# A change to a kernel

A Trainium2 kernel in Tile. Each change is traced through the code before it is run; then its result is given, and at the end why.

## The inputs

From the reference program:

~~~python
D_MODEL = 1024
BATCH = 1
SEQ = 512
DEPTH = 2
GRID_W = 64
CTX_LEN = 256
N_EVEN = (DEPTH + 1) // 2
N_ODD = DEPTH // 2
N_HEADS = 8
Q_LORA = 384
KV_LORA = 256
NOPE_DIM = 64
ROPE_DIM = 32
QK_DIM = NOPE_DIM + ROPE_DIM
V_DIM = 64
ROPE_THETA = 10000.0
Q_BLOCK = 128
CONV_CH = 512
CONV_W = 31
A_IN = Q_LORA + KV_LORA + ROPE_DIM + 2 * CONV_CH
MIX_WIDTH = N_HEADS * V_DIM + CONV_CH
SG_DIM = 2 * D_MODEL
CHUNK = 128
SG_GROUPS = 8
SG_CH = SG_DIM // SG_GROUPS
N_GROUPS = 4
EXPERTS_PER_GROUP = 8
N_EXPERTS = N_GROUPS * EXPERTS_PER_GROUP
TOP_K = 2
D_EXPERT = 256
kernel_name = "hybrid_mla_conformer_gmlp_hmoe_dit"
~~~

The reference program's inputs, by name, type and shape:

~~~text
x: float32 [1, 512, 1024]
c: float32 [1, 1024]
ctx: float32 [1, 256, 1024]
c_ctx: float32 [1024]
w_ada: float32 [2, 1024, 6144]
b_ada: float32 [2, 6144]
norm1_g: float32 [2, 1024]
norm2_g: float32 [2, 1024]
a_w_in: float32 [1, 1024, 1696]
a_q_norm_g: float32 [1, 384]
a_w_uq: float32 [1, 384, 768]
a_kv_norm_g: float32 [1, 256]
a_w_ukv: float32 [1, 256, 1024]
a_q_g: float32 [1, 96]
a_k_g: float32 [1, 96]
b_w_dw: float32 [1, 31, 512]
b_b_dw: float32 [1, 512]
b_ln_g: float32 [1, 512]
b_ln_b: float32 [1, 512]
ab_w_out: float32 [1, 1024, 1024]
c_w_in: float32 [1, 1024, 4096]
c_b_in: float32 [1, 4096]
c_ln_g: float32 [1, 2048]
c_ln_b: float32 [1, 2048]
c_w_s: float32 [1, 8, 128, 128]
c_b_s: float32 [1, 8, 128]
c_w_out: float32 [1, 2048, 1024]
moe_w_group: float32 [2, 1024, 4]
moe_b_group: float32 [2, 4]
moe_w_router: float32 [2, 4, 1024, 8]
moe_b_router: float32 [2, 4, 8]
moe_w_gate: float32 [2, 32, 1024, 256]
moe_w_up: float32 [2, 32, 1024, 256]
moe_w_down: float32 [2, 32, 256, 1024]
~~~

## The kernel

This version passes the check below. Parts that the changes do not touch are left out, as marked.

~~~python
import math
import numpy as np
from contextlib import ExitStack, contextmanager
import concourse.bass as bass
import concourse.tile as tile
from concourse import mybir
F32 = mybir.dt.float32
F32R = mybir.dt.float32r
BF16 = mybir.dt.bfloat16
I32 = mybir.dt.int32
AF = mybir.ActivationFunctionType
OP = mybir.AluOpType
AX = mybir.AxisListType
PSUM = bass.MemoryType.PSUM
DRAM = bass.MemoryType.DRAM
P = 128
D = 1024
NT = 4
BIG = 3.0e38
SLOT = 64
# ... lines 21 to 24 left out
def row_bc(ap, n):
    return bass.AP(tensor=ap.tensor, offset=ap.offset, ap=[[0, P], [1, n]])
class K:
    pass
class Later:
    def __init__(self):
        self.q, self.bg, self.rate, self.credit = [], [], 1.0, 0.0
# ... lines 32 to 35 left out
    def tick(self):
        for e in self.q:
            e[0] -= 1
        due = [e for e in self.q if e[0] <= 0]
        self.q = [e for e in self.q if e[0] > 0]
        for e in due:
# ... lines 42 to 56 left out
def rsqrt(k, dst, src, shape, tag):
    nc = k.nc
    y = k.small.tile(shape, F32, name="rs_y", tag="rsy" + tag)
    a = k.small.tile(shape, F32, name="rs_a", tag="rsa" + tag)
    yi = y.bitcast(I32)
    nc.vector.tensor_scalar(yi, src.bitcast(I32), 1, None, op0=OP.arith_shift_right)
    nc.vector.tensor_scalar(yi, yi, -1.0, float(0x5F3759DF), op0=OP.mult, op1=OP.add)
    for it in range(3):
        nc.vector.tensor_tensor(a, y, y, op=OP.mult)
        nc.vector.scalar_tensor_tensor(a, a, -0.5, src, op0=OP.mult, op1=OP.mult)
        nc.vector.scalar_tensor_tensor(dst if it == 2 else y, a, 1.5, y, op0=OP.add, op1=OP.mult)
def rms(k, dst, ss, width, shape, tag):
    nc = k.nc
    m = k.small.tile(shape, F32, name="rm_m", tag="rmm" + tag, bufs=2)
    y = k.small.tile(shape, F32, name="rm_y", tag="rmy" + tag, bufs=2)
    a = k.small.tile(shape, F32, name="rm_a", tag="rma" + tag, bufs=2)
    nc.scalar.activation(y, ss, AF.Sqrt, bias=k.eps6, scale=1.0 / width)
    nc.vector.tensor_scalar(m, ss, 1.0 / width, EPS, op0=OP.mult, op1=OP.add)
    nc.vector.reciprocal(y, y)
    nc.vector.tensor_tensor(a, y, y, op=OP.mult)
    nc.vector.scalar_tensor_tensor(a, a, -0.5, m, op0=OP.mult, op1=OP.mult)
    nc.vector.scalar_tensor_tensor(dst, a, 1.5, y, op0=OP.add, op1=OP.mult)
def logits_of(k, rows, wr, pl, c0):
    nc = k.nc
    t = k.work.tile([P, 4, P], F32, name="h2T", tag="w2", bufs=NW2)
    ps = bank(k, "ps_t")
    for c in range(4):
        nc.tensor.transpose(ps[:, c * P:(c + 1) * P], rows[:, c * P:(c + 1) * P], k.ident)
    nc.scalar.copy(t.rearrange("p a b -> p (a b)"), ps)
# ... lines 86 to 93 stand in the diff
        self.er = k.small.tile([P, 2, NT], F32, name="er", tag="er")
    def tile(self, i):
        k, v, sm = self.k, self.k.nc.vector, self.k.small
        g, e = self.lg[:, i, 0:4], self.lg[:, i, 4:36]
        mx, er = self.mx, self.er
        r4 = k.rio[:, 28:32]
        t4 = sm.tile([P, 4], F32, name="t4", tag="rt4", bufs=2)
        gr = sm.tile([P, 1], F32, name="gr", tag="rgr", bufs=2)
        t = sm.tile([P, 32], F32, name="t32", tag="rt32", bufs=2)
        em = sm.tile([P, 32], F32, name="em", tag="rem", bufs=2)
        v.tensor_reduce(mx[:, 0, i:i + 1], g, axis=AX.X, op=OP.max)
        v.scalar_tensor_tensor(t4, g, mx[:, 0, i:i + 1], r4, op0=OP.is_ge, op1=OP.mult)
        v.tensor_reduce(gr, t4, axis=AX.X, op=OP.max)
        v.tensor_scalar(t4, r4, gr, -BIG, op0=OP.not_equal, op1=OP.mult)
        v.tensor_tensor(em.rearrange("p (g x) -> p g x", g=4), e.rearrange("p (g x) -> p g x", g=4),
                        t4[:, :, None].to_broadcast([P, 4, 8]), op=OP.add)
        for c in range(2):
            m, r = mx[:, 1 + c, i:i + 1], er[:, c, i:i + 1]
            v.tensor_reduce(m, em, axis=AX.X, op=OP.max)
            v.scalar_tensor_tensor(t, em, m, k.rio, op0=OP.is_ge, op1=OP.mult)
            v.tensor_reduce(r, t, axis=AX.X, op=OP.max)
            v.tensor_scalar(self.EL[:, c, i], k.rio, r, None, op0=OP.is_equal)
            if c == 0:
                v.scalar_tensor_tensor(em, self.EL[:, 0, i], -BIG, em, op0=OP.mult, op1=OP.add)
            v.tensor_scalar(self.EL[:, 2 + c, i], k.rio, r, None, op0=OP.is_lt)
        for q in range(2):
            v.tensor_tensor(self.Eb[:, i, 32 * q:32 * q + 32], self.EL[:, 2 * q, i], self.EL[:, 2 * q + 1, i], op=OP.add)
    def end(self, res):
        k = self.k
        nc, v, sm = k.nc, k.nc.vector, k.small
# ... lines 124 to 133 left out
        tmp = k.work.tile([P, 2, 8, 32], F32, name="tmp", tag="w2", bufs=NW2)
        v.tensor_tensor(tmp[:, 0].rearrange("p (c t) e -> p c t e", c=2), E,
                        rk[:, 0:128].rearrange("p (t e) -> p t e", e=32)[:, None].to_broadcast([P, 2, NT, 32]), op=OP.mult)
        v.tensor_reduce(ro[:, 0], tmp[:, 0], axis=AX.X, op=OP.add)
# ... lines 138 to 142 left out
        R = [k.work.tile([P, 4, P], BF16, name="R", tag="w2", bufs=NW2) for _ in range(2)]
        io = lambda n, w: k.iota_bf[:, None, 0:w].to_broadcast([P, n, w])
        for a in range(2):
            v.tensor_tensor(B0[:, :, :, a], E.rearrange("p c t (e x) -> p (c t) e x", e=2)[:, :, :, 0],
                            k.tok[:, a][:, :, None].to_broadcast([P, 8, 2]), op=OP.mult)
        v.tensor_copy(fb[:, 0], ro[:, 0])
        v.tensor_tensor(R0, io(8, 64), fb[:, 0][:, :, None].to_broadcast([P, 8, 64]), op=OP.is_equal)
# ... lines 150 to 153 left out
        pin(v.tensor_tensor(tmp[:, 1], E.rearrange("p c t e -> p (c t) e"), pc[:, 32:64][:, None, :].to_broadcast([P, 8, 32]), op=OP.mult))
        v.tensor_reduce(ro[:, 1], tmp[:, 1], axis=AX.X, op=OP.add)
        it = sm.tile([P, 6, 8], I32, name="it", tag="it")
# ... lines 157 to 159 left out
        v.tensor_scalar(it[:, 4], it[:, 3], 127, None, op0=OP.bitwise_and)
# ... lines 161 to 163 left out
        with nc.allow_low_precision(reason="whole numbers under 512"):
            v.tensor_reduce(res.g0, p0[:, 0:2], axis=AX.X, op=OP.add)
        v.tensor_tensor(B[:, 1], k.iota[:, 0:8][:, None, :].to_broadcast([P, 8, 8]), ft[:, 1][:, :, None].to_broadcast([P, 8, 8]), op=OP.is_equal)
        for a in range(2):
            v.tensor_tensor(B[:, a], B[:, 1], k.tok[:, a][:, :, None].to_broadcast([P, 8, 8]), op=OP.mult)
        for c in range(2):
            v.tensor_tensor(R[c], io(4, P), fb[:, 1, 4 * c:4 * c + 4][:, :, None].to_broadcast([P, 4, P]), op=OP.is_equal)
        for q in range(8):
            nc.tensor.matmul(pp[:, 0:16], R[q // 4][:, q % 4], B[:, :, q], start=(q == 0), stop=(q == 7))
        with nc.allow_low_precision(reason="whole numbers under 512"):
            v.tensor_reduce(res.gi, pp[:, 0:16].rearrange("p (a n) -> p n a", a=2), axis=AX.X, op=OP.add)
        pin(v.tensor_copy(it[:, 0], ro[:, 0]))
        v.tensor_scalar(it[:, 1], it[:, 0], 63, None, op0=OP.bitwise_and)
        v.tensor_scalar(it[:, 2], it[:, 0], 6, 5, op0=OP.arith_shift_right, op1=OP.logical_shift_left)
        v.scalar_tensor_tensor(ft[:, 2], ft[:, 4], SLOT - 1024.0, it[:, 1], op0=OP.add, op1=OP.max)
        v.scalar_tensor_tensor(ft[:, 3], it[:, 2], 32.0, self.er.rearrange("p c t -> p (c t)"), op0=OP.add, op1=OP.subtract)
        self.cc = sm.tile([P, 64], F32, name="cc", tag="cc")
        v.tensor_copy(self.cc, pc[:, 0:64])
        self.ft = ft
    def starts(self, res):
        k, cc = self.k, self.cc
        v = k.nc.vector
        cm = k.small.tile([P, 16], F32, name="cm", tag="cm")
        for r in range(8):
            v.tensor_scalar(res.start[:, r], cc[:, 32:64], float(SLOT * r), 1024.0 - SLOT, op0=OP.add, op1=OP.min)
        v.tensor_tensor(cm, cc[:, 0:16], cc[:, 16:32], op=OP.max)
        v.tensor_copy(res.cnt[:, 0, :], cm)
        res.most = k.work.tile([P, 1], I32, name="most", tag="most")
        v.tensor_reduce(res.most, cm, axis=AX.X, op=OP.max)
        v.tensor_scalar(cc[:, 0:32], cc[:, 0:32], float(SLOT), None, op0=OP.is_gt)
        v.scalar_tensor_tensor(res.cnt[:, 2, :], cc[:, 16:32], 2.0, cc[:, 0:16], op0=OP.mult, op1=OP.add)
        v.tensor_scalar(cc[:, 0:16], cm, 2.0 * SLOT, None, op0=OP.is_gt)
        v.scalar_tensor_tensor(res.cnt[:, 3, :], res.cnt[:, 2, :], 3.0, cc[:, 0:16], op0=OP.is_equal, op1=OP.max)
        v.tensor_scalar(cm, cm, float(SLOT - 1), None, op0=OP.add)
        v.tensor_copy(res.cnt[:, 1, :], cm)
        v.tensor_scalar(res.cnt[:, 1, :], res.cnt[:, 1, :], 6, None, op0=OP.arith_shift_right)
        d = k.small.tile([P, 2, 16], F32, name="d", tag="rd")
        v.tensor_scalar(d[:, 0], res.cnt[:, 2, :], 2.0, None, op0=OP.is_equal)
# ... lines 202 to 204 left out
    def weights(self, res):
        k, mx = self.k, self.mx
        nc, v, sm = k.nc, k.nc.vector, k.small
# ... lines 208 to 213 left out
        self.S = k.work.tile([P, 2, 4, P], F32, name="S", tag="S")
        self.C = [k.work.tile([P, 4, 2, 64], F32, name="C", tag=f"C{c}") for c in range(2)]
        v.tensor_tensor(ex, self.lg[:, :, 0:4], mx[:, 0][:, :, None].to_broadcast([P, NT, 4]), op=OP.subtract)
# ... lines 217 to 220 left out
        for c in range(2):
            v.tensor_tensor(self.S[:, c], i2, self.ft[:, 2, 4 * c:4 * c + 4][:, :, None].to_broadcast([P, 4, P]), op=OP.is_equal)
        v.tensor_reduce(den, ex, axis=AX.X, op=OP.add)
# ... lines 224 to 226 left out
        v.tensor_tensor(w[:, 1], w[:, 0], dl, op=OP.mult)
    def columns(self, r):
        k = self.k
        v = k.nc.vector
        b = lambda a: a[:, :, None].to_broadcast([P, 4, 64])
        f = self.ft[:, 3]
        if r:
            f = k.small.tile([P, 8], F32, name="fr", tag="fr")
            v.tensor_scalar(f, self.ft[:, 3], -32.0 * r, None, op0=OP.add)
        for c, C in enumerate(self.C):
# ... lines 237 to 243 stand in the diff
def pair(j):
    return 8 * (j % 2) + j // 2
class Stream:
    def __init__(self, k, l):
        self.k, self.l, self.n, self.t, self.more = k, l, 0, {}, -1
    def emit(self, n=1, done=None):
        k, l = self.k, self.l
        for _ in range(n):
            if self.n == 96:
                return
            p, j = divmod(self.n, 6)
            self.n += 1
            p = pair(p)
            e = p + 16 * (j % 2)
            shape = [P, 4, 512] if j < 4 else [P, 2, D]
            if self.more == done:
                self.more = (self.n - 1) // 6
                t = k.work.tile(shape, F32, name="w", tag="more")
            else:
                t = W(k, shape, "w")
            if j < 4:
                k.nc.sync.dma_start(t, k.w_gu[l, e, j // 2])
            else:
                k.nc.sync.dma_start(t, k.w_down[l, e])
            self.t[p, j] = t
# ... lines 269 to 272 left out
def moe_bufs(k):
    m = K()
    ps = [k.psum.tile([P, 512], F32, name=f"mps{i}", tag=f"mps{i}", bufs=1) for i in range(8)]
    m.pg, m.ph, m.py, m.po = ps[0], ps[1], ps[2:4], ps[4:8]
    m.xT = k.work.tile([P, 8, P], F32, name="xT", tag="xT")
    m.mix = k.work.tile([P, D], F32, name="mix", tag="mix")
    m.xr = m.mix[:, 0:512].rearrange("p (c s) -> p c s", c=8)
    m.sg, m.h = m.mix[:, 512:768], m.mix[:, 768:1024]
    m.row = [k.work.tile([P, D], F32, name=f"row{i}", tag=f"y{i}") for i in range(2)]
    m.g2 = k.work.tile([P, D], F32, name="g2", tag="g2")
    m.hT = m.sg.rearrange("p (f s) -> p f s", f=2)
    m.xs = [W(k, [P, 2, D], "xs") for _ in range(4)]
    m.ic = k.small.tile([P, 2], I32, name="ic", tag="ic")
    m.t4 = k.small.tile([P, NT], F32, name="t4", tag="t4")
    m.tw = k.small.tile([P, 2, 2], F32, name="tw", tag="tw")
# ... lines 288 to 302 left out
class Outs:
    def __init__(self, oh, y):
        self.oh, self.y = oh, y
        self.left = ()
    def where(self, k, m, tok):
        eng = k.nc.vector
        eng.tensor_scalar(m.t4, k.noff, tok, None, op0=OP.add)
        eng.tensor_tensor(self.oh.rearrange("p (i t) -> p i t", i=NT), k.iota[:, None, :].to_broadcast([P, NT, P]),
                                m.t4[:, :, None].to_broadcast([P, NT, P]), op=OP.is_equal)
    def add(self, k, m, X, tiles):
        for i in tiles:
            for n in range(2):
                self.add_half(k, m, X, i, n)
    def sum_half(self, k, po, i, n, start=True, stop=True):
        for y in self.y:
            k.nc.tensor.matmul(po, self.oh[:, i * P:i * P + P], y[:, 512 * n:512 * n + 512],
                               start=start and y is self.y[0], stop=stop and y is self.y[-1])
    def add_half(self, k, m, X, i, n, side=SIDE):
        c = slice(512 * n, 512 * n + 512)
        po = m.po[(2 * i + n) % 4]
        if (i, n) in self.left:
            m.one.sum_half(k, po, i, n, stop=False)
        self.sum_half(k, po, i, n, (i, n) not in self.left)
        if (i, n) in side:
            k.nc.scalar.copy(m.tmp, po)
            k.nc.gpsimd.tensor_tensor(X[i][:, c], X[i][:, c], m.tmp, op=OP.add)
            return
        k.nc.vector.tensor_tensor(X[i][:, c], X[i][:, c], po, op=OP.add)
def weigh(k, m, py, w, s, c, hi, lo):
    nc = k.nc
    nc.vector.scalar_tensor_tensor(py[s], py[s], w[s], m.g2[s, c], op0=OP.mult, op1=OP.mult)
    nc.scalar.copy(hi, py[s])
    return lambda: nc.vector.tensor_tensor(lo, py[s], hi.bitcast(F32), op=OP.subtract)
def down(k, m, st, p):
    nc = k.nc
    for n in range(2):
        for f in range(2):
            for h in range(2):
                nc.tensor.matmul(m.py[n][64 * h:64 * h + 64, :], m.hT[:, f, 64 * h:64 * h + 64],
                                 st.dn(p, h, f)[:, 512 * n:512 * n + 512], start=(f == 0), stop=(f == 1))
def weighed(k, m, w, tok):
    m.one.where(k, m, tok)
    parts = []
    for n in range(2):
        c = slice(512 * n, 512 * n + 512)
# ... lines 348 to 354 stand in the diff
        for q, s in enumerate((a, b)):
            nc.tensor.matmul(m.ph[s, 256:512], m.xr[:, c], st.gu(p, h, c)[:, 256 * q:256 * q + 256], start=(c == 0), stop=(c == 7))
    nc.scalar.activation(m.sg[a], m.ph[a, 256:512], AF.Silu)
    nc.vector.tensor_tensor(m.h[a], m.sg[a], m.ph[b, 256:512], op=OP.mult)
    fill(0)
    turn(k, m, 64)
    fill(1)
# ... lines 362 to 367 stand in the diff
        c = slice(512 * q, 512 * q + 512)
        parts.append(weigh(k, m, m.py[1], w, s, c, m.two.y[0][s, c], m.two.y[0][o, c]))
    for low in parts:
        low()
def experts(k, l, m, st, res, rt, h2d, X, ahead, done):
    nc, tc = k.nc, k.tc
    def count(row, p, most):
        return nc.values_load(res.cnt[0:1, row, p:p + 1], min_val=0, max_val=most,
                              skip_runtime_bounds_check_because="counts of at most 512 tokens")
    PE = mybir.EngineType.PE
    def ahead_of(label, row, p, most, limit):
        c = nc.values_load(res.cnt[0:1, row, p:p + 1], engines=(PE,), min_val=0, max_val=most,
                           skip_runtime_bounds_check_because="counts of at most 512 tokens")
        tc.mark_branch_hint_location(label, hint=c > limit, engines=(PE,))
    def window(x, at, act=False):
        e = mybir.EngineType
        o = nc.values_load(at, engines=(e.Activation if act else e.DVE,), min_val=0, max_val=1024 - SLOT,
                           skip_runtime_bounds_check_because="starts of at most 960")
        for c in range(4):
            (nc.scalar.copy if act else nc.vector.tensor_copy)(x[:, 2 * c:2 * c + 2], m.xs[c][:, :, bass.ds(o, SLOT)])
    def windows(j):
        p = pair(j)
        for h in range(2):
            window(m.xT[:, :, 64 * h:64 * h + 64], res.start[0:1, 0, p + 16 * h:p + 16 * h + 1], True)
    w = k.work.tile([P, 2, D], F32, name="rows", tag="more")
    a, b = m.row[::-1]
    stage = [w[:, 0], w[:, 1], a, b, m.g2, a, b, m.g2, a]
    def gather(n):
        nc.gpsimd.indirect_dma_start(out=stage[n], out_offset=None, in_=h2d[:, :],
                                     in_offset=bass.IndirectOffsetOnAxis(ap=res.g0 if n == 0 else res.gi[:, n - 1:n], axis=0))
    def rows(n):
# ... lines 399 to 401 left out
            for c in range(4):
                nc.tensor.transpose(ps[:, c * P:c * P + P], g[:, (4 * b + c) * P:(4 * b + c + 1) * P], k.ident)
            for c in range(4):
                f = 4 * b + c
                d = m.xT[:, f] if n == 0 else m.xs[f // 2][:, f % 2, (n - 1) * P:n * P]
                ab = k.a2c[:, f:f + 1], k.shc[:, f:f + 1]
                if b:
                    nc.vector.tensor_scalar(d, ps[:, c * P:c * P + P], *ab, op0=OP.mult, op1=OP.add)
                else:
                    nc.scalar.activation(d, ps[:, c * P:c * P + P], AF.Identity, scale=ab[0], bias=ab[1])
# ... lines 412 to 425 stand in the diff
            if q == "w":
                rt.weights(res)
                nc.scalar.activation(m.t4[:, 0:1], k.eps6, AF.Silu)
            elif q == "c":
                rt.columns(0)
            elif q == "s":
                rt.starts(res)
            else:
                rounds()
        if n == 1:
            st.emit(1, -1)
        if 5 <= n + 3 < 9 and n + 3 >= NG:
            gather(n + 3)
        for q in FIRST.get(n, ""):
# ... lines 440 to 442 left out
                act(k, m)
            elif q == "t":
                turn(k, m)
            elif q == "d":
                ahead_of(f"few{l}_0", 0, pair(0), 512, SLOT)
                down(k, m, st, pair(0))
            else:
                windows(1)
    row_tile(k, l, 5, [m.g2])
    with tc.If(nc.values_load(res.most[0:1], min_val=0, max_val=512, skip_runtime_bounds_check_because="counts of at most 512 tokens") > 2 * SLOT):
# ... lines 453 to 474 stand in the diff
        window(m.xr, res.second[0:1, p:p + 1], True)
# ... lines 476 to 481 stand in the diff
            with tc.If(count(2, p, 3) == 2) as other:
                again(k, m, st, p, 1, *one(1, p + 16), fill)
            with other.Else():
                again(k, m, st, p, 0, *one(1, p), fill)
        def others(before, after):
            with tc.If(count(2, p, 3) == 3):
                window(m.xr, res.start[0:1, 1, p + 16:p + 17])
                again(k, m, st, p, 1, *one(1, p + 16), before)
                after()
            with tc.If(count(0, p, 512) > 2 * SLOT):
                nr = count(1, p, 8)
                with tc.For_i(2, nr, 1) as r:
                    for h in range(2):
                        at = bass.ds(r * 32 + p + 16 * h, 1)
                        nc.vector.tensor_copy(m.ic[:, h:h + 1], res.start.rearrange("p r e -> p (r e)")[:, at])
                        nc.vector.tensor_copy(m.tw[:, h, 0:1], res.w.rearrange("p r e -> p (r e)")[:, at])
                        nc.vector.tensor_copy(m.tw[:, h, 1:2], res.tok.rearrange("p r e -> p (r e)")[:, at])
                    for h in range(2):
                        window(m.xr, m.ic[0:1, h:h + 1])
                        again(k, m, st, p, h, m.tw[:, h, 0:1], m.tw[:, h, 1:2], before)
                        after()
        two = lambda: m.two.add(k, m, X, range(4))
        few = tc.If(count(0, p, 512) <= SLOT, preferred_fallthrough_block=False, label=f"few{l}_{j}")
        with few as more:
            if not last:
                first(j + 1, m.one)
            elif l == 1:
                for n, i in ends:
                    m.one.add_half(k, m, X, i, n, ())
                    done(i, n)
        with more.Else():
            if not last:
                def fill(q):
                    for i, n in FILL[q]:
                        m.one.add_half(k, m, X, i, n)
                ahead_of(f"both{l}_{j}", 3, p, 1, 0)
                second(fill)
                both = tc.If(count(3, p, 1) <= 0, preferred_fallthrough_block=False, label=f"both{l}_{j}")
                with both as rest:
                    pass
                with rest.Else():
                    for i, n in LEFT:
                        m.one.add_half(k, m, X, i, n)
                    nc.vector.tensor_scalar(m.one.oh, m.one.oh, 0.0, None, op0=OP.mult)
                    others(lambda q: m.two.add(k, m, X, (2 * q, 2 * q + 1)), lambda: None)
                m.two.left = LEFT
                first(j + 1, m.two)
                m.two.left = ()
            elif l == 0:
                second(lambda q: None)
                two()
                with tc.If(count(3, p, 1) > 0):
                    others(lambda q: None, two)
            else:
                with tc.If(count(3, p, 1) > 0) as rare:
                    second(lambda q: None)
                    two()
                    others(lambda q: None, two)
                    for n, i in ends:
                        m.one.add_half(k, m, X, i, n, ())
                        done(i, n)
                with rare.Else():
                    ps = m.po + [m.pg, m.py[0], m.ph]
                    def sums(q):
                        for e in range(4 * q, min(7, 4 * q + 4)):
                            m.one.sum_half(k, ps[e], ends[e][1], ends[e][0], stop=False)
                    second(sums)
                    for e, (n, i) in enumerate(ends):
                        c = slice(512 * n, 512 * n + 512)
                        if e == 7:
                            m.one.sum_half(k, ps[0], i, n, stop=False)
                        m.two.sum_half(k, ps[e % 7], i, n, start=False)
                        nc.vector.tensor_tensor(X[i][:, c], X[i][:, c], ps[e % 7], op=OP.add)
                        done(i, n)
        st.emit(6, j)
        if j == 14:
            ahead()
    if l == 0:
        nc.scalar.activation(m.t4[:, 0:1], k.eps6, AF.Sqrt)
        done(lambda i, n: m.one.add_half(k, m, X, i, n, SIDE0))
def W(k, shape, name, dt=F32):
    return k.big.tile(shape, dt, name=name, tag="W")
# ... lines 564 to 571 left out
def split(k, hi, lo, src, eng=None, pin=None):
    for i in (k.nc.scalar.copy(hi, src), (eng or k.nc.vector).tensor_tensor(lo, src, hi.bitcast(F32), op=OP.subtract)):
        if pin:
            pin(i)
def ada(k, l, g):
    nc = k.nc
    ps = bank(k, "ps_ada")
    for c in range(8):
        w = W(k, [P, 2048], "wada")
# ... lines 581 to 583 left out
        if c == 7 - ROWAHEAD:
            br = k.work.tile([P, 512], F32, name="brow", tag="w2", bufs=NW2)
            b = k.b_ada[l:l + 1, 2048 * g:2048 * g + 2048]
            nc.sync.dma_start(br, bass.AP(tensor=b.tensor, offset=b.offset, ap=[[512, 4], [0, 32], [1, 512]]))
            if g != 1:
                h = slice(64, P) if g == 0 else slice(0, 64)
                nr = k.work.tile([P, 512], F32, name="nrow", tag="w2", bufs=NW2)
                b = (k.norm2 if g else k.norm1)[l:l + 1, :]
                nc.sync.dma_start(nr[h], bass.AP(tensor=b.tensor, offset=b.offset, ap=[[512, 2], [0, 32], [1, 512]]))
        if c < 7:
            yield
# ... lines 595 to 597 left out
    else:
        nc.vector.scalar_tensor_tensor(sb, ps, k.ones2[:, g // 2:g // 2 + 1], br, op0=OP.add, op1=OP.add)
# ... lines 600 to 602 left out
    if g:
        for _ in range(COLWAIT):
            yield
# ... lines 606 to 611 left out
def row_tile(k, l, part, ts):
    n = D // len(ts)
    for j, t in enumerate(ts):
        k.nc.gpsimd.dma_start(t, k.rowd[l][part:part + 1, n * j:n * j + n].to_broadcast([P, n]))
def norm_rows(k, X, root=True):
    nc = k.nc
    n = len(X)
    ss = k.small.tile([P, n], F32, name="ss", tag=f"ss{n}")
    for i in range(n):
        jk = k.work.tile([P, D], BF16, name="jk", tag="w2", bufs=NW2)
        nc.scalar.activation(jk, X[i], AF.Square, accum_out=ss[:, i:i + 1])
    rs = k.small.tile([P, n], F32, name="rs", tag=f"rs{n}")
    if root:
        rms(k, rs, ss, D, [P, n], f"n{n}")
    else:
        nc.vector.tensor_scalar(ss, ss, 1.0 / D, EPS, op0=OP.mult, op1=OP.add)
# ... lines 628 to 630 left out
class Parts:
    def __init__(self, k, nk, n, name):
        self.n, self.per = n, 2048 // n
        nt = -(-nk // self.per)
        self.t = [[W(k, [P, self.per, n], name + "hl"[q], F32R) for _ in range(nt)] for q in range(2)]
# ... lines 636 to 651 left out
def load_raw(k, src, n, name):
    raw = W(k, [P, 2048 // n, n], name)
    k.nc.sync.dma_start(raw[:, 0:src.shape[1]], src)
    return raw
def load_parts(k, src, nk, n, name, eng=None, pin=None, got=None):
    per = 2048 // n
    out = Parts(k, nk, n, name)
    for q in range(0, nk, per):
        m = min(per, nk - q)
        j = q // per
        raw = got or load_raw(k, src[j], n, name)
# ... lines 663 to 667 left out
def rope(k, out, src, tmp, i, h):
    nc = k.nc
    cs = k.cs[:, i, 0:32][:, None, :].to_broadcast([P, h, 32])
    nc.gpsimd.tensor_tensor(out, src, cs, op=OP.mult)
    for a in range(2):
        sn = k.cs[:, i, 32 + 16 * a:48 + 16 * a][:, None, :].to_broadcast([P, h, 16])
        nc.gpsimd.tensor_tensor(tmp[:, :, 16 * a:16 * a + 16], src[:, :, 16 - 16 * a:32 - 16 * a], sn, op=OP.mult)
    nc.gpsimd.tensor_tensor(out, out, tmp, op=OP.add)
def head_rstd(k, ps, width, per, add, name, root=True):
# ... lines 677 to 680 left out
    ss = k.small.tile([P, 8], F32, name="hss", tag="hss", bufs=2)
    nc.vector.tensor_reduce(ss, sq[:, :, 0:width], axis=AX.X, op=OP.add)
    if add is not None:
        nc.vector.tensor_scalar(ss, ss, add, None, op0=OP.add)
    rs = k.small.tile([P, 8], F32, name="hrs", tag="hrs", bufs=2)
# ... lines 686 to 691 left out
def heads_T(k, tok, dst, gcol):
    nc = k.nc
    for b in range(2):
        ps = bank(k, "ps_hd")
        for h in range(4):
            nc.tensor.transpose(ps[0:QK, h * P:(h + 1) * P], tok[:, 4 * b + h, :], k.ident)
# ... lines 698 to 702 left out
def conv_steps(k, z, acc, ya):
    nc, pin = k.nc, k.tc.keep_in_program_order
    for m, j in enumerate([15] + [j for j in range(31) if j != 15]):
# ... lines 706 to 720 left out
        yield
    sm = [k.work.tile([P, 512], F32, name="csum", tag="w2", bufs=NW2) for _ in range(2)]
# ... lines 723 to 725 left out
    for _ in range(NY):
# ... lines 727 to 752 left out
def attention_mixer(k, x, ctx, extra, proj):
    nc, q = k.nc, k.q
    X = k.tiles(x, 4, "X")
# ... lines 756 to 792 left out
    w0 = Parts(k, 8, 512, "wab")
# ... lines 794 to 796 left out
    for t in range(4):
# ... lines 798 to 803 left out
        if t == 2:
            Ct = W(k, [P, 2, D], "C")
            nc.sync.dma_start(Ct, ctx.rearrange("(i p) d -> p i d", p=P))
            C = [Ct[:, 0], Ct[:, 1]]
# ... lines 808 to 830 left out
    k.tc.keep_in_program_order(nc.sync.dma_start(gains, bass.AP(tensor=k.rowp.tensor, offset=k.rowp.offset + ROWS, ap=[[0, P], [1, 640]])))
# ... lines 832 to 837 left out
    def latent(i):
        hp, r = (hx, i) if i < 4 else (hc, i - 4)
        jobs = [(384, 672, 2, gains[:, 384:640], kvT)] + ([(0, 384, 3, gains[:, 0:384], qT)] if i < 4 else [])
        st = k.small.tile([P, 4], F32, name="lst", tag="lst", bufs=3)
# ... lines 842 to 862 left out
        for m, (a, b, n, gain, dst) in enumerate(jobs):
            ps, t = ts[m]
            nc.vector.scalar_tensor_tensor(t[:, 0:n * P], ps[:, 0:n * P], st[:, 2 + m:3 + m], gain, op0=OP.mult, op1=OP.mult)
            def go(t=t, n=n, dst=dst):
                pt = bank(k, "ps_latT")
# ... lines 868 to 935 left out
def attend(k, qx, kx, kc, vt, y, extra, query, proj):
# ... lines 937 to 954 left out
    def values(u):
# ... lines 956 to 960 left out
        for a, b in ((0, 4), (4, 6)):
            pt = bank(k, "ps_pT")
            for c in range(a, b):
                nc.tensor.transpose(pt[:, (c - a) * P:(c - a + 1) * P], pr[:, c * P:(c + 1) * P], k.ident)
            src = pt[:, 0:(b - a) * P].rearrange("p (c t) -> p c t", c=b - a)
# ... lines 966 to 994 left out
class Gated:
    def __init__(self, k, X):
        self.k, self.X, self.h = k, X, {}
# ... lines 998 to 1008 left out
        st = k.small.tile([P, 2], F32, name="st1", tag="st1", bufs=2)
# ... lines 1010 to 1019 left out
def gmlp_mixer(k, gm, x2d, extra):
    nc, q, pin = k.nc, k.q, k.tc.keep_in_program_order
    X = gm.X
    def w_in(n, s, eng=None, pin=None, got=None):
        return load_parts(k, gm.cols(n, s), 8, 256, "wc", eng, pin, got)
    first, early = [w_in(4, 0, nc.gpsimd, pin, gm.raw[0]), None], gm.raw[1]
# ... lines 1026 to 1071 left out
    for n in range(4):
        def take(i, s, ps, br, n=n):
            d = v[n][:, i, 256 * s:256 * s + 256]
            nc.vector.tensor_tensor(d, ps, br, op=OP.add)
            def rest():
# ... lines 1077 to 1082 left out
        block(4 + n, take, None if n else first, None if n else start)
    rws = W(k, [P, 8, P], "rws")
    nc.sync.dma_start(rws, k.c_wsT)
    split(k, ws[:, 0], ws[:, 1], rws)
    vr = k.small.tile([P, 4], F32, name="vr", tag="vr")
# ... lines 1088 to 1092 left out
    for n in range(4):
        U = W(k, [P, 4, 512], "u")
# ... lines 1095 to 1128 left out
class Project:
    def __init__(self, k, w, n):
        self.k, self.w, self.n = k, w, n
        self.todo = [(s, j) for s in range(2) for j in range(n)]
        self.got = []
# ... lines 1134 to 1137 left out
    def run(self, T, finish, each, turn):
# ... lines 1139 to 1145 left out
        for s in range(2):
            acc = [bank2(k, "ps_o") for _ in range(2)]
# ... lines 1148 to 1171 left out
def finisher(k, l, g1, X1, logits, wr, rb, h2d, rt):
    nc = k.nc
    row_tile(k, l, 2, [g1])
    base = k.small.tile([P, 36], F32, name="lbase", tag="lbase")
    part = k.small.tile([P, 4, 36], F32, name="lpart", tag="lpart")
    st = k.small.tile([P, 4, 4], F32, name="st", tag="st")
# ... lines 1178 to 1183 left out
    def finish(i, s, ps):
        c = slice(512 * s, 512 * s + 512)
        t = k.work.tile([P, 512], F32, name="res", tag="w2", bufs=NW2)
# ... lines 1187 to 1189 left out
        if s:
            nc.vector.tensor_tensor(st[:, i, 2:3], st[:, i, 0:1], st[:, i, 1:2], op=OP.add)
            rms(k, st[:, i, 3:4], st[:, i, 2:3], D, [P, 1], "r")
        def go():
# ... lines 1194 to 1198 left out
            lg = logits[:, i, :]
            nc.vector.tensor_tensor(lg, pl[:, :36], part[:, i], op=OP.add)
            nc.vector.scalar_tensor_tensor(lg, lg, st[:, i, 3:4], base, op0=OP.mult, op1=OP.add)
            k.q.push(LATE, lambda: rt.tile(i))
        def row():
            for h in range(2):
                r = k.work.tile([P, 512], F32, name="row", tag="w2", bufs=NW2)
# ... lines 1206 to 1208 left out
        if s:
            k.q.push(3, row)
# ... lines 1211 to 1239 left out
def body(tc, nc, x, ctx, cc, w_ada, w_ada0, b_ada, norm1, norm2, w_ab, w_glu, w_lat, w_uq, w_ukv, ab_w_out, c_w_in, c_b_in, c_lng, c_lnb, c_wsT,
# ... lines 1241 to 1244 left out
    k.const = es.enter_context(tc.tile_pool(name="const", bufs=1))
    k.small = es.enter_context(tc.tile_pool(name="small", bufs=1))
    k.big = es.enter_context(tc.tile_pool(name="big", bufs=NSLOT))
    @contextmanager
    def phase(name):
        with tc.tile_pool(name=name, bufs=1, reuse_waits="tile") as pool, \
             tc.tile_pool(name=name + "_ps", bufs=4, space=PSUM, reuse_waits="tile") as ps:
            k.work, k.psum = pool, ps
            yield
    dr = es.enter_context(tc.tile_pool(name="dr", bufs=1, space=DRAM))
# ... lines 1255 to 1259 left out
    cst = k.const
    k.rowp = rowp
    def tiles(src, n, name):
        t = [W(k, [P, 2, D], name) for _ in range(n // 2)]
        for j in range(n // 2):
            nc.sync.dma_start(t[j], src[256 * j:256 * j + 256].rearrange("(i p) d -> p i d", p=P))
# ... lines 1266 to 1268 left out
    ccs = cst.tile([P, 8, 2], F32, name="ccs")
    nc.sync.dma_start(ccs, cc)
    ct = cst.tile([P, const.shape[1]], F32, name="ct")
    nc.sync.dma_start(ct, const)
    cl = cst.tile([P, cols.shape[1]], F32, name="cl")
    nc.sync.dma_start(cl, cols)
    rp = cst.tile([P, ROWS], F32, name="rp")
    nc.sync.dma_start(rp, row_bc(rowp, ROWS))
    k.ident, k.iota = ct[:, 0:128], ct[:, 256:384]
    k.tok1 = ct[:, 384:392]
    k.tok = ct[:, 694:710].rearrange("p (a q) -> p a q", a=2)
    k.sel, k.ones2 = ct[:, 392:400], ct[:, 400:402]
# ... lines 1281 to 1283 left out
    k.tri_bf = cst.tile([P, P], BF16, name="tri")
# ... lines 1285 to 1288 left out
    k.iota_bf = cst.tile([P, P], BF16, name="iota_bf")
    nc.vector.tensor_copy(k.iota_bf, k.iota)
    k.ones_bf = cst.tile([P, P], BF16, name="ones")
    nc.vector.memset(k.ones_bf, 1.0)
    k.avg = cst.tile([P, 1], F32, name="avg")
    nc.vector.memset(k.avg, 1.0 / 512)
    k.eps5 = cst.tile([P, 1], F32, name="eps5")
    nc.vector.memset(k.eps5, 1e-5)
    k.eps6 = cst.tile([P, 1], F32, name="eps6")
# ... lines 1298 to 1312 left out
    k.sc = cst.tile([P, 8, 32], F32, name="sc")
    nc.gpsimd.memset(k.sc, 0.0)
    nc.scalar.activation(k.sc[:, :, 0:2], ccs, AF.Silu)
    k.mod = cst.tile([P, 2, 8, 2], F32, name="mod")
    k.shc, k.a2c = [cst.tile([P, 8], F32, name=n) for n in ("shc", "a2c")]
    k.q = Later()
    k.rowd = [dr.tile([6, D], F32, name=f"rowd{l}") for l in range(2)]
    h2d = dr.tile([512, D], F32, name="h2d")
    res = K()
    res.cnt = cst.tile([P, 4, 16], I32, name="cnt")
    res.start = cst.tile([P, 8, 32], I32, name="start")
    res.second = cst.tile([P, 16], I32, name="second")
    res.gi = cst.tile([P, 8], I32, name="gi")
    res.g0 = cst.tile([P, 1], I32, name="g0")
# ... lines 1327 to 1332 stand in the diff
        pin(nc.sync.dma_start(wr, w_r[l].rearrange("(k p) f -> p k f", p=P)))
        lg = k.small.tile([P, NT, 36], F32, name="lg", tag="lg")
        return wr, lg, rp[:, 192 + 36 * l:228 + 36 * l]
    def moe(l, st, rt, X, ahead, done):
        st.emit(NPRE - st.n)
        m = moe_bufs(k)
        with tc.manual_schedule():
            experts(k, l, m, st, res, rt, h2d, X, ahead, done)
    k.rtag = ("t3", 4)
    with phase("mix0"):
        def extra():
            for l, g in ((0, 1), (0, 2), (1, 0)):
                yield from ada(k, l, g)
                yield
        ex = extra()
        proj = Project(k, ab_w_out, 2)
        T = attention_mixer(k, x, ctx, ex, proj)
        for _ in ex:
            pass
        proj.fetch()
# ... lines 1353 to 1359 stand in the diff
            st.emit(PRE0[2 * s + n])
            if s == 0 and n == 0:
                shift()
        proj.run(T, fin, each, 3)
        k.q.flush()
        rt.end(res)
    with phase("moe0"):
        def done(add):
            for i in range(4):
                for n in range(2):
                    add(i, n)
# ... lines 1371 to 1373 left out
        moe(0, st, rt, X1, gm.ahead, done)
    x2d = dr.tile([512, D], F32, name="x2d")
    k.rtag = ("ln", 1)
    with phase("mix1"):
        def extra():
            for g in (1, 2):
                yield from ada(k, 1, g)
                yield
        ex = extra()
        proj = Project(k, c_w_out, 4)
        T = gmlp_mixer(k, gm, x2d, ex)
        proj.fetch()
        for _ in ex:
            pass
# ... lines 1388 to 1394 stand in the diff
            if s == 0 and n == 2:
                shift()
        proj.run(T, fin, each, 1)
        k.q.flush()
        rt.end(res)
    with phase("moe1"):
        def done(i, n):
            c = slice(512 * n, 512 * n + 512)
            nc.sync.dma_start(out[i * P:(i + 1) * P, c], X2[i][:, c])
        moe(1, st, rt, X2, lambda: None, done)
    es.close()
def by_partition(w):
    *lead, r, n = w.shape
    return np.moveaxis(w.reshape(*lead, r // P, P, n), -2, -3)
def pieces(w, r, c):
    a, b = w.shape[0] // r, w.shape[1] // c
    return by_partition(w.reshape(a, r, b, c).transpose(2, 0, 1, 3))
def arrange(i):
    f = {n: np.asarray(v) for n, v in i.items()}
    a = {}
    a["x"] = f["x"].reshape(512, D)
    a["ctx"] = f["ctx"].reshape(256, D)
    a["cc"] = np.stack([f["c"].reshape(8, P).T, f["c_ctx"].reshape(8, P).T], -1)
    a["w_ada"] = f["w_ada"].reshape(2, 8, P, 3, 2048).transpose(0, 3, 1, 2, 4)
    a["w_ada0"] = pieces(f["w_ada"][0][:, 0:2048], D, 256)
# ... lines 1420 to 1426 left out
    a["c_w_in"], a["c_b_in"], a["c_lng"], a["c_lnb"] = pieces(f["c_w_in"][0], D, 256), f["c_b_in"], f["c_ln_g"], f["c_ln_b"]
    a["c_wsT"] = f["c_w_s"][0].transpose(2, 0, 1)
    a["c_w_out"] = pieces(f["c_w_out"][0], 512, 512)
    a["w_r"] = np.concatenate([f["moe_w_group"], f["moe_w_router"].transpose(0, 2, 1, 3).reshape(2, D, 32)], -1)
    gu = [f[n].reshape(2, 32, 2, 4, P, 256).transpose(0, 1, 2, 4, 3, 5) for n in ("moe_w_gate", "moe_w_up")]
    a["w_gu"] = np.concatenate(gu, -1)
    a["w_down"] = by_partition(f["moe_w_down"].reshape(2, 32, 256, D))
    def padded(v):
        return np.concatenate([v, np.ones(P - v.shape[0], v.dtype)])[:, None]
# ... lines 1436 to 1450 left out
    tok = p[:, None] + 1 + 128 * np.tile(np.arange(4), 2)
    sel = np.stack([p == 32 * j + s for s in range(2) for j in range(4)] + [p >= 64, p < 64], -1)
    a["const"] = np.concatenate([np.eye(P), np.triu(np.ones((P, P)), 1), np.tile(p, (P, 1)), tok, sel, cs, np.tile(-128 * np.arange(4), (P, 1)), np.tile(32 - np.arange(32), (P, 1)),
                                 np.tile(p[:, None], (1, 8)), np.tile(128 * (np.arange(8) % 4), (P, 1))], 1).astype(np.float32)
    return {n: np.ascontiguousarray(v) for n, v in a.items()}
def kernel(**inputs):
# ... lines 1457 to 1460 left out
    aps = {n: nc.dram_tensor(f"in_{n}_dram", a.shape, mybir.dt.from_np(a.dtype), kind="ExternalInput").ap()
           for n, a in arrays.items()}
    out = nc.dram_tensor("out_0_dram", (512, D), F32, kind="ExternalOutput").ap()
# ... lines 1464 to 1466 left out
    return r.results[0]["out_0_dram"].reshape(1, 512, D)
~~~

## The check

Each version is built for the chip and then run in the instruction-level simulator with its race detector on. The run must end, and the outputs must be finite and agree with the reference within bounds. A version can fail by a data race, a semaphore race, a deadlock, NaN or inf, wrong values, a read of memory that it has not written, or a refusal by the build. The simulator fills memory that was never written with NaN and refuses most reads of bytes that still belong to an earlier tile. Tile gives a tile its slot at its first write; tiles of one tag take their slots in the order in which the code first writes them, while other ready work may be reordered; a deadlock over slots is found when the kernel is built.

## Change 1, to the kernel above

~~~diff
--- before.py
+++ after.py
@@ -86,8 +86,8 @@
     for c in range(4):
         nc.tensor.matmul(pl[:, :36], t[:, c, :], wr[:, c0 + c, :], start=(c == 0), stop=(c == 3))
 class Route:
-    def __init__(self, k, logits):
-        self.k, self.lg = k, logits
+    def __init__(self, k, logits, rows):
+        self.k, self.lg, self.rows = k, logits, rows
         self.EL = k.work.tile([P, 4, NT, 32], F32, name="EL", tag=k.rtag[0], bufs=k.rtag[1])
         self.Eb = k.small.tile([P, NT, 64], BF16, name="Eb", tag="Eb")
         self.mx = k.small.tile([P, 3, NT], F32, name="mx", tag="mx")
@@ -237,7 +237,7 @@
             s = slice(4 * c, 4 * c + 4)
             v.tensor_tensor(C[:, :, 0], k.iota[:, None, 0:64].to_broadcast([P, 4, 64]), b(f[:, s]), op=OP.is_equal)
             v.tensor_tensor(C[:, :, 1], C[:, :, 0], b(self.w[:, s]), op=OP.mult)
-            v.tensor_tensor(C[:, :, 0], C[:, :, 0], b(k.tok1[:, s]), op=OP.mult)
+            v.tensor_tensor(C[:, :, 0], C[:, :, 0], b(self.rows[:, s]), op=OP.mult)
     def rounds(self, pt):
         for q in range(8):
             self.k.nc.tensor.matmul(pt, self.S[:, q // 4, q % 4], self.C[q // 4][:, q % 4].rearrange("p a e -> p (a e)"), start=(q == 0), stop=(q == 7))
@@ -348,7 +348,7 @@
         parts.append(weigh(k, m, m.py[n], w, slice(0, P), c, *(y[:, c] for y in m.one.y)))
     for low in parts:
         low()
-def again(k, m, st, p, h, w, tok, fill):
+def hidden(k, m, st, p, h, fill):
     nc = k.nc
     a, b = slice(0, 64), slice(64, P)
     for c in range(8):
@@ -362,6 +362,9 @@
     for f in range(2):
         for q, s in enumerate((a, b)):
             nc.tensor.matmul(m.py[1][s, :], m.hT[:, f, 0:64], st.dn(p, h, f)[:, 512 * q:512 * q + 512], start=(f == 0), stop=(f == 1))
+def again(k, m, st, p, h, w, tok, fill):
+    hidden(k, m, st, p, h, fill)
+    a, b = slice(0, 64), slice(64, P)
     m.two.where(k, m, tok)
     parts = []
     for q, (s, o) in enumerate(((a, b), (b, a))):
@@ -412,14 +415,34 @@
     for n in range(NG):
         gather(n)
     pt = m.po[3][:, 0:P]
+    sent = l == 1
     def rounds():
         rt.rounds(pt)
         for h in range(2):
             s = slice(64 * h, 64 * h + 64)
             nc.vector.tensor_scalar(res.tok0[s], pt[s, 16 * h:16 * h + 16], -1.0, None, op0=OP.add)
             nc.vector.tensor_copy(res.w0[s], pt[s, 64 + 16 * h:80 + 16 * h])
-        nc.vector.tensor_scalar(res.tok[:, 1], pt[:, 32:64], -1.0, None, op0=OP.add)
+        if sent:
+            places(res.tok0, 1.0, 0.0)
+        places_of(1, 1, pt[:, 32:64])
         nc.vector.tensor_copy(res.w[:, 1], pt[:, 96:128])
+    def places(t, a, b):
+        v, n = nc.vector, t.shape[1]
+        e = rt.cc[:, 0:n]
+        v.tensor_scalar(e, t, -1.0, k.far, op0=OP.is_equal, op1=OP.mult)
+        v.tensor_tensor(t, t, e, op=OP.add)
+        i = k.small.tile([P, 4], I32, name="pi", tag="pi")[:, 0:n // 16]
+        for q in range(n // 16):
+            v.tensor_copy(i[:, q:q + 1], t[:, 16 * q + 15:16 * q + 16])
+        v.tensor_scalar(i, i, 511, None, op0=OP.bitwise_and)
+        v.tensor_scalar(t, t, a, b, op0=OP.mult, op1=OP.add)
+        for q in range(n // 16):
+            v.tensor_copy(t[:, 16 * q + 15:16 * q + 16], i[:, q:q + 1])
+    def places_of(r, n, src):
+        t = res.tok[:, r:r + n].rearrange("p r e -> p (r e)")
+        nc.vector.tensor_scalar(t, src, -1.0, None, op0=OP.add)
+        if sent:
+            places(t, 2.0, k.ones2[:, 0:1])
     for n in range(9):
         rows(n)
         for q in AUX.get(n, ""):
@@ -453,22 +476,55 @@
         for r in (2, 4, 6):
             rt.columns(r)
             rt.rounds(pt)
-            nc.vector.tensor_scalar(res.tok[:, r:r + 2].rearrange("p r e -> p (r e)"), pt[:, 0:64], -1.0, None, op0=OP.add)
+            places_of(r, 2, pt[:, 0:64])
             nc.vector.tensor_copy(res.w[:, r:r + 2].rearrange("p r e -> p (r e)"), pt[:, 64:128])
     tile = lambda shape, tag: k.work.tile(shape, F32R, name="o" + tag, tag=tag)
-    m.one = Outs(tile([P, 512], "oh"), [tile([P, D], f"y{i}") for i in range(2)])
-    m.two = Outs(tile([P, 512], "C0"), [tile([P, D], "S")])
-    m.tmp = k.work.tile([P, 512], F32, name="tmp", tag="C1")
+    def outs():
+        m.one = Outs(tile([P, 512], "oh"), [tile([P, D], f"y{i}") for i in range(2)])
+        m.two = Outs(tile([P, 512], "C0"), [tile([P, D], "S")])
+        m.tmp = k.work.tile([P, 512], F32, name="tmp", tag="C1")
+    if sent:
+        ys = [k.work.tile([P, D], F32, name="ys", tag=f"y{i}") for i in range(2)]
+        yx = k.work.tile([P, D], F32, name="yx", tag="S")[:, 0:512]
+    else:
+        outs()
+    def send(n, row, y):
+        ix = k.small.tile([P, 1], I32, name="ix", tag="ix", bufs=3)
+        nc.vector.tensor_copy(ix, row)
+        nc.gpsimd.indirect_dma_start(out=k.yd[:, :] if n == D else k.yd.rearrange("r (h d) -> (r h) d", h=2), in_=y, in_offset=None,
+                                     out_offset=bass.IndirectOffsetOnAxis(ap=ix, axis=0), bounds_check=1024 * (D // n) - 1, oob_is_err=False)
+    def once(j, p):
+        y = ys[j % 2]
+        for n in range(2):
+            c = slice(512 * n, 512 * n + 512)
+            nc.vector.scalar_tensor_tensor(y[:, c], m.py[n], res.w0[:, p:p + 1], m.g2[:, c], op0=OP.mult, op1=OP.mult)
+        send(D, res.tok0[:, p:p + 1], y)
+    def more_of(p, h, w, row):
+        hidden(k, m, st, p, h, lambda q: None)
+        for q in range(2):
+            s, c = slice(64 * q, 64 * q + 64), slice(512 * q, 512 * q + 512)
+            nc.vector.scalar_tensor_tensor(yx[s], m.py[1][s], w[s], m.g2[s, c], op0=OP.mult, op1=OP.mult)
+        send(512, row, yx)
     def first(j, due):
         ahead_of(f"few{l}_{j}", 0, pair(j), 512, SLOT)
         gate_up(k, m, st, pair(j), range(8))
         act(k, m)
-        due.add(k, m, X, (0, 1))
+        if due:
+            due.add(k, m, X, (0, 1))
         turn(k, m)
         if j < 15:
             windows(j + 1)
-        due.add(k, m, X, (2, 3))
+        if due:
+            due.add(k, m, X, (2, 3))
     ends = [(n, i) for n in range(2) for i in range(4)]
+    def summed():
+        for i in range(4):
+            t = W(k, [P, 2, D], "yt")
+            nc.sync.dma_start(t, k.yd.rearrange("(c t p) d -> t p c d", c=2, p=P)[i])
+            for n in range(2):
+                c = slice(512 * n, 512 * n + 512)
+                for a in range(2):
+                    nc.vector.tensor_tensor(X[i][:, c], X[i][:, c], t[:, a, c], op=OP.add)
     for j in range(16):
         p = pair(j)
         last = j == 15
@@ -476,6 +532,39 @@
         ahead_of(f"few{l}_{j}", 0, p, 512, SLOT)
         if j:
             down(k, m, st, p)
+        if sent and not last:
+            once(j, p)
+            few = tc.If(count(0, p, 512) <= SLOT, preferred_fallthrough_block=False, label=f"few{l}_{j}")
+            with few as more:
+                first(j + 1, None)
+            with more.Else():
+                ahead_of(f"both{l}_{j}", 3, p, 1, 0)
+                with tc.If(count(2, p, 3) == 2) as other:
+                    more_of(p, 1, res.w[:, 1, p + 16:p + 17], res.tok[:, 1, p + 16:p + 17])
+                with other.Else():
+                    more_of(p, 0, res.w[:, 1, p:p + 1], res.tok[:, 1, p:p + 1])
+                both = tc.If(count(3, p, 1) <= 0, preferred_fallthrough_block=False, label=f"both{l}_{j}")
+                with both as rest:
+                    pass
+                with rest.Else():
+                    with tc.If(count(2, p, 3) == 3):
+                        window(m.xr, res.start[0:1, 1, p + 16:p + 17])
+                        more_of(p, 1, res.w[:, 1, p + 16:p + 17], res.tok[:, 1, p + 16:p + 17])
+                    with tc.If(count(0, p, 512) > 2 * SLOT):
+                        with tc.For_i(2, count(1, p, 8), 1) as r:
+                            for h in range(2):
+                                at = bass.ds(r * 32 + p + 16 * h, 1)
+                                for b, t in ((m.ic[:, h:h + 1], res.start), (m.tw[:, h, 0:1], res.w), (m.tw[:, h, 1:2], res.tok)):
+                                    nc.vector.tensor_copy(b, t.rearrange("p r e -> p (r e)")[:, at])
+                            for h in range(2):
+                                window(m.xr, m.ic[0:1, h:h + 1])
+                                more_of(p, h, m.tw[:, h, 0:1], m.tw[:, h, 1:2])
+                first(j + 1, None)
+            st.emit(6, j)
+            continue
+        if sent:
+            outs()
+            summed()
         weighed(k, m, res.w0[:, p:p + 1], res.tok0[:, p:p + 1])
         one = lambda r, e: (res.w[:, r, e:e + 1], res.tok[:, r, e:e + 1])
         def second(fill):
@@ -1327,6 +1416,12 @@
     res.tok0 = cst.tile([P, 16], F32, name="tok0")
     res.w0 = cst.tile([P, 16], F32, name="w0")
     res.tok = cst.tile([P, 8, 32], F32, name="tok")
+    k.yd = dr.tile([1024, D], F32, name="yd")
+    k.tok2 = cst.tile([P, 8], F32, name="tok2")
+    for c in range(2):
+        nc.vector.tensor_scalar(k.tok2[:, 4 * c:4 * c + 4], k.tok1[:, 4 * c:4 * c + 4], 512.0 * c, None, op0=OP.add)
+    k.far = cst.tile([P, 1], F32, name="far")
+    nc.vector.tensor_scalar(k.far, k.tok1[:, 0:1], 8192.0, None, op0=OP.add)
     res.w = cst.tile([P, 8, 32], F32, name="rw")
     def router(l):
         wr = k.work.tile([P, 8, 36], F32, name="wr", tag="wr")
@@ -1353,7 +1448,7 @@
         X1 = tiles(x, 4, "X1")
         wr, lg, rb = router(0)
         st = Stream(k, 0)
-        rt = Route(k, lg)
+        rt = Route(k, lg, k.tok1)
         g1 = k.work.tile([P, 2, 6, P], F32, name="g1", tag="PT", bufs=2).rearrange("p a b c -> p (a b c)")[:, 0:D]
         fin, shift = finisher(k, 0, g1, X1, lg, wr, rb, h2d, rt)
         def each(s, n):
@@ -1388,7 +1483,7 @@
         X2 = tiles(x2d, 4, "X2")
         wr, lg, rb = router(1)
         st = Stream(k, 1)
-        rt = Route(k, lg)
+        rt = Route(k, lg, k.tok2)
         fin, shift = finisher(k, 1, k.work.tile([P, D], F32, name="g1", tag="vs", bufs=3), X2, lg, wr, rb, h2d, rt)
         def each(s, n):
             st.emit(PRE1[4 * s + n])
~~~

### Trace

1. Hunks in diff order.
- `Route.__init__`: new argument `rows`, kept as `self.rows`.
- `columns`: the value put into C is `self.rows` instead of `k.tok1`.
- `again` is split: `hidden` holds the gate, up and down work, and `again` keeps the one-hot part.
- `rounds`: new `places` and `places_of`. They touch `res.tok0`, `res.tok`, `rt.cc` and a small int tile of tag "pi".
- The rounds for r = 2, 4, 6 now go through `places_of`.
- `outs()` is deferred when `sent` (l == 1). New tiles `ys` (tags y0, y1) and `yx` (tag S), with `send`, `once`, `more_of` and `summed` (four W tiles read from `k.yd`).
- `first` takes `due=None`.
- The loop over j has a new path for `sent and not last`; the last trip calls `outs()` and `summed()`.
- `body`: a DRAM tile `k.yd` [1024, D], plus `k.tok2` and `k.far`.
- The two `Route` calls pass `k.tok1` and `k.tok2`.

2. Row numbers. `tok` in the constants is p + 1 + 128·i, tiled twice, so `tok1` holds token + 1 for both choices. `k.tok2` adds 512·c to columns 4c..4c+3. In layer 1 a filled slot therefore returns token + 512·c + 1, and after the −1 it is a row in 0..1023. All 1024 (token, choice) pairs have distinct rows. An empty slot returns 0, then −1.

3. `places` on `tok0`, n = 16. For an empty slot `e = (t == -1) * far` with far = p + 8193, so t becomes 8192 + p. A filled row stays as it is. Column 15 is copied to int and masked with 511, giving the token 0..511, or p for an empty slot. With a = 1, b = 0 the others keep their row. Does masking an empty slot to token p add a false contribution? No weight is put into an empty slot by the C/S matmul, so its `w0` is 0 and a finite product vanishes. `i` is [P,4] sliced to `n // 16` columns, and n is 16, 32 or 64, so the indices fit.

4. Half rows. For r ≥ 1, t becomes 2t + `ones2[:, 0:1]`. `sel` ends with `[p >= 64, p < 64]`, so the addend is 0 below partition 64 and 1 above. `more_of` writes `yx[s]` for q = 0 from columns 0:512 on partitions 0..63 and q = 1 on 64..127. The view `"r (h d) -> (r h) d"` numbers the halves 2r + h, which matches. Columns 15 and 31 (and 47, 63 for n = 64) are overwritten with the plain token, as expert pair 15 needs.

5. Out-of-range rows. `bounds_check=1024 * (D // n) - 1` is 1023 for full rows and 2047 for halves. Empty entries are at least 8192 or 16384, and `oob_is_err=False` drops them. The Trainium skill warns that a scatter's indices must be unique within one DMA; step 2 gives unique rows, so that warning is met.

6. `rt.cc` as scratch. `e = rt.cc[:, 0:n]` overwrites what `starts` reads. Whether "s" runs before the rounds entry depends on `AUX`, which is left out. This is left open and carries no weight here.

7. Is `m.xr` filled for `more_of` in the new path? The retained line `window(m.xr, res.second[0:1, p:p + 1], True)` stands at the loop top, ahead of `ahead_of` and `down`, so it runs on every trip. The third window is loaded explicitly with `window(m.xr, res.start[0:1, 1, ...])`, and the For_i body loads `m.ic`. The operands of `hidden` are therefore written. `fill` is `lambda q: None`; both calls return at once.

8. Scatter buffers. `once` alternates `ys[j % 2]`, written in both halves of 512 columns before `send(D, ...)`; `yx` is written on both partition halves before its send. The PSUM operand of each VectorE operation is the only tensor input from PSUM. The DMA reads SBUF and writes DRAM and is issued from gpsimd, as an indirect transfer must be. Tile orders reuse of `ys`, `yx` and "ix" against those DMAs.

9. Which rows of `k.yd` are written? Every write goes through `send`, called from `once` and `more_of`, both only under `if sent and not last:`.
- j = 0: p = pair(0) = 0, experts 0 and 16.
- j = 7: p = 8·1 + 3 = 11, experts 11 and 27.
- j = 14: p = 0 + 7 = 7, experts 7 and 23.
- j = 15: p = 8 + 7 = 15, experts 15 and 31. `last` is true, the path is skipped, and these tokens are added through one-hot matmuls.

So the rows for pairs (token, choice) routed to experts 15 and 31 are not scattered. Indeed column 15 holds a token rather than a row.

10. Which rows are read? `summed` loops i = 0..3 and loads `k.yd.rearrange("(c t p) d -> t p c d", c=2, p=P)[i]`, which is rows 128i + p and 512 + 128i + p. Over four trips that covers all 1024 rows. Then `nc.vector.tensor_tensor(X[i][:, c], X[i][:, c], t[:, a, c], op=OP.add)` adds both choices for every token, without a mask.

11. Is there some initial write of `yd`? It is a new name, created by `k.yd = dr.tile([1024, D], F32, name="yd")`. The lines after it compute `tok2` and `far` only. No memset, no copy and no DMA of zeros to it appears in the diff, and unchanged lines cannot name it. Layer 0 has `sent` false, so it leaves no data there either. The one-hot contribution for experts 15 and 31 goes into X, not into `yd`.

12. Are there tokens at experts 15 and 31? With 512 tokens, two choices and 32 experts, the mean is 32 pairs per expert. Experts 15 and 31 lie in groups 1 and 3, so both would have to be empty for every row to be written. That is very unlikely. Each pair at those experts leaves one row of 1024 floats unwritten.

13. What follows: the unwritten rows hold the simulator's NaN fill. `yd` is its own DRAM tile, so these are not bytes of an earlier tile that would be refused. The load moves NaN into `t`, the add puts it into X[i] for those tokens, and `done(i, n)` stores X to `out`.

14. Remaining places. `summed` takes four W tiles; `st.emit` has ended by then and earlier expert tiles are dead, but NSLOT is left out, so no slot deadlock can be shown. `outs()` on the last trip rewrites tags y0, y1, S, C0 and C1 after their last readers in program order. Layer 0 uses `tok1` and `sent` false, and `places_of` reduces to the former −1, so it is unchanged.

15. Weighing: the row arithmetic, half layout and dropped indices close. The certain fault is steps 9 to 11: all rows of `yd` are added, but those of the last expert pair have no writer and no zero fill. It holds on every schedule as soon as one token chooses expert 15 or 31. The forecast is NaN in the layer 1 output, with a report as an unwritten read as the nearest alternative.

Verdict before the run: it produces NaN or inf (chance of passing: 4 in 100).

### Result

The version produced NaN or inf.

~~~text
NonfiniteError: yd_105 has 39936 nan elements, 15.234375%
~~~

## Trying a fix

Steps 9 to 13 found it. In `yd_105`, 39936 elements are 39 rows of 1024; 15.234375% of 262144 (256 rows) is one `summed` load. A repair can define the rows that experts 15 and 31 leave unwritten; zeros keep the unmasked sum.

~~~diff
--- before.py
+++ after.py
@@ -1443,4 +1443,9 @@
         proj = Project(k, ab_w_out, 2)
         T = attention_mixer(k, x, ctx, ex, proj)
+        yz = k.work.tile([P, 512], F32, name="yz", tag="w2", bufs=NW2)
+        nc.gpsimd.memset(yz, 0.0)
+        for r in range(8):
+            for n in range(2):
+                nc.sync.dma_start(k.yd[r * P:(r + 1) * P, 512 * n:512 * n + 512], yz)
         for _ in ex:
             pass
~~~

Sixteen plain DMAs write zeros to all 1024 rows of `yd` before any `send`; Tile orders the scatters after them. Rows of experts 15 and 31 then add zero, and their one-hot sums reach X as before. `yz` takes one rotating slot of tag w2, of the usual 2048 bytes, so no space is added. Risks are a slot or ordering conflict in mix0 and a hidden fault: `rt.cc` may be overwritten before `starts` reads it, since `AUX` is left out. Chance of passing: 77 in 100.

The patched version passed the check.

The run confirms that writing zeros to all 1024 rows lets the version pass; the patched version was not run on a chip. The patch cures the fault and keeps the scatter. Its cost is 4 MiB of writes into `k.yd` and, for a while, one w2 slot. The words "of the usual 2048 bytes" agree with the printed w2 tiles. Neither the forecast's slot conflict nor its `rt.cc` risk, which rested on the left-out `AUX`, showed as a fault.

## Why change 1 failed

The deciding rule comes from the code: every row that is summed must have been written, by a scatter or by an initial fill. Before the change no such scratch tensor stood between the experts and X: the one-hot matmuls wrote a whole PSUM tile, with zeros for tokens that an expert pair did not serve.

On a chip (not run) the same adds would take whatever DRAM held into `X`, so the output would be harmed unless those bytes happened to be zero.

The trace in hindsight. Steps 9 to 12 decided it, and they hold.

Steps 13 and 15 go too far: "The forecast is NaN in the layer 1 output", whereas the message names `yd_105`, so the NaN was reported in the scratch tensor, likely at the load, before `X` or `out`.

Step 6 left open a point that rests on the left-out `AUX`. Step 14's "`st.emit` has ended by then" rested on the left-out `NPRE`; slots also depend on the left-out `NSLOT`. The patched version keeps that code, so the check found no fault in either.

The result also settles that the unwritten rows count as NaN rather than as a refused read.

To carry over. When a change scatters results into a new DRAM scratch tensor and later adds every row of it, list the rows that each trip writes, the skipped last trip included, and look for an initial zero fill of the rest, or for a sum that leaves the rest out.
